# A change to a kernel

A Trainium2 kernel in raw Bass. Each change is traced through the code before it is run; then its result is given, and at the end why.

## The inputs

From the reference program:

~~~python
D_MODEL = 1024
BATCH = 1
SEQ = 512
DEPTH = 2
A_HEADS = 8
A_HEAD_DIM = 64
IDX_HEADS = 8
IDX_DIM = 64
TOPK_MAX = 256
B_HEADS = 8
Q_RANK = 256
KV_RANK = 128
NOPE_DIM = 64
ROPE_DIM = 32
V_DIM = 64
ROPE_THETA = 10000.0
NUM_BUCKETS = 32
MAX_DISTANCE = 128
D_FF = 2816
CONV_WIDTH = 3
Q_BLOCK = 128
LN_EPS = 1e-5
RMS_EPS = 1e-6
DEEPNORM_ALPHA = (2 * DEPTH) ** 0.25
DEEPNORM_BETA = (8 * DEPTH) ** -0.25
A_WIDTH = A_HEADS * A_HEAD_DIM
B_WIDTH = B_HEADS * V_DIM
SPLIT_SIZES = (A_WIDTH, A_WIDTH, A_WIDTH, IDX_HEADS * IDX_DIM, IDX_DIM, IDX_HEADS,
               Q_RANK, KV_RANK, ROPE_DIM, D_MODEL, D_MODEL)
IN_WIDTH = sum(SPLIT_SIZES)
CHUNK = 64
N_A_LAYERS = DEPTH // 2
N_B_LAYERS = DEPTH - N_A_LAYERS
RET_HEADS = 8
RET_QK_DIM = D_MODEL // RET_HEADS
RET_V_DIM = 2 * RET_QK_DIM
RET_QK_WIDTH = RET_HEADS * RET_QK_DIM
RET_WIDTH = RET_HEADS * RET_V_DIM
RET_IN_WIDTH = 2 * RET_QK_WIDTH + 2 * RET_WIDTH
DIFF_HEADS = 8
DIFF_V_DIM = 2 * DIFF_HEAD_DIM
EPS = 1e-6
def setup_inputs(seed=0):
    out = dict(first_inputs(seed))
    for name, value in second_inputs(seed + 1).items():
        if name != "x":
            out[name + "_2"] = value
    return out
def setup_inputs(seed=0):
    import zlib
    import numpy as np
    out = dict(_drawn_inputs(seed))
    spreads = {}
    factors = {'rel_bias': 8.0,
     'b_ada': 4.835,
     'q_norm_g': 8.0,
     'kv_norm_g': 8.0,
     'conv_b': 8.0,
     'kv_norm_2': 3.154,
     'lam_q2_2': 25.488,
     'lam_k2_2': 200.0,
     'sub_norm_b_2': 119.314,
     'lam_k1_2': 4.104}
    for name, (base, spread) in spreads.items():
        noise = np.random.default_rng([zlib.crc32(name.encode()), seed]).standard_normal(out[name].shape)
        drawn = base * np.exp(spread * noise) if base else spread * noise
        out[name] = jnp.asarray(drawn.astype(out[name].dtype))
    for name, factor in factors.items():
        out[name] = (out[name] * factor).astype(out[name].dtype)
    return out
~~~

## The kernel

This version passes the check below. Parts that the changes do not touch are left out, as marked.

~~~python
import math
from contextlib import ExitStack
import numpy as np
import concourse.bass as bass
from concourse import mybir
fp32 = mybir.dt.float32
fp32r = mybir.dt.float32r
bf16 = mybir.dt.bfloat16
i32 = mybir.dt.int32
ALU = mybir.AluOpType
ACT = mybir.ActivationFunctionType
P = 128
D = 1024
S = 512
DEPTH = 2
KD = D // P
NB = S // P
H = 8
HD = 64
# ... lines 20 to 27 left out
LAMBDA_INIT = 0.8 - 0.6 * math.exp(-0.3 * 1)
LN_EPS, RMS_EPS = 1e-5, 1e-6
SLOT = 2048
GSLOT = 11 * P
KB = 1024
# ... lines 33 to 37 left out
SLOT2_Q, SLOT2_V, SLOT2_GATE, SLOT2_OUTA, SLOT2_K2, SLOT2_V2, SLOT2_Q2, SLOT2_G2, SLOT2_OUTB, SLOTS2 = (
    0, 8, 16, 24, 32, 36, 40, 44, 48, 52)
TILE2_Q, TILE2_V, TILE2_GATE, TILE2_OUTA, TILE2_K2, TILE2_V2, TILE2_Q2, TILE2_G2, TILE2_OUTB, TILES2 = (
# ... lines 41 to 43 left out
Q_PRE, Q_POST, Q_KVN, Q_SUB, Q_LAM, NP2 = 0, 16, 32, 40, 41, 41 + 256
C_ID, C_ONE, C_MEAN, C_TRI, C_INV, C_SGN, C_LNE, C_RMSE, C_SEL, C_HALF, C_HOT, C_THR, NC = (
# ... lines 46 to 69 left out
    for at, half in ((D_RC, 64), (D_DC, 32)):
# ... lines 71 to 74 left out
    for at, half in ((D_SW1, 64), (D_SW2, 32)):
# ... lines 76 to 83 left out
def build(nc, a):
    ctx = ExitStack()
    with ctx:
        base = -(-nc.sbuf_base // 64) * 64
        def sb(name, shape, at, dt=fp32):
            return nc.alloc_sbuf_tensor_at(name, shape, dt, offset=base + int(at))
        def sem(name):
            return ctx.enter_context(nc.semaphore(name))
        x = sb("x", [P, KD, S], 0)
        w_raw = [sb(f"w_raw{i}", [P, SLOT], (16 + 8 * i) * KB) for i in range(2)]
        w_hi = [sb(f"w_hi{i}", [P, SLOT], (32 + 8 * i) * KB, fp32r) for i in range(2)]
        w_lo = [sb(f"w_lo{i}", [P, SLOT], (48 + 8 * i) * KB, fp32r) for i in range(2)]
        h_hi = sb("h_hi", [P, KD, S], 64 * KB, fp32r)
        h_lo = sb("h_lo", [P, KD, S], 80 * KB, fp32r)
        at = 96 * KB
        fixed = {}
        def keep(name, cols, dt=fp32):
            nonlocal at
            fixed[name] = sb(name, [P, cols], at, dt)
            at += -(-cols * 4 // 32) * 32
            return fixed[name]
        ck = keep("ck", C_SEL)
        rope = keep("rope", 2 * S)
# ... lines 107 to 109 left out
        par2 = keep("par2", NP2)
        mod = [keep(f"mod{i}", 48) for i in range(DEPTH)]
        csilu = keep("csilu", 8)
        iw_tok = keep("iw_tok", 32)
        nmax = keep("nmax", 64)
        esum = keep("esum", 64)
        rsum = keep("rsum", 64)
        top8 = keep("top8", 8)
        small = keep("small", 32)
# ... lines 119 to 124 stand in the diff
        ln_eps, rms_eps = ck[:, C_LNE:C_LNE + 1], ck[:, C_RMSE:C_RMSE + 1]
        gates = sb("gates", [P, KD, S], 109 * KB)
        gates_b = sb("gates_b", [P, KD, S], 141 * KB)
# ... lines 128 to 158 left out
        ht = [sb(f"ht{i}", [P, S], (187 + 2 * i) * KB) for i in range(2)]
        sq = [sb(f"sq{i}", [P, S], (191 + 2 * i) * KB) for i in range(2)]
        rstd = sb("rstd", [P, S], 195 * KB)
# ... lines 162 to 172 left out
        wb = [sb(f"wb{i}", [P, 2, 32], 157 * KB + 128 * i, bf16) for i in range(3)]
# ... lines 174 to 200 left out
        y2 = sb("y2", [P, KD, S], 141 * KB)
        rt2 = [sb(f"rt2{i}", [P, S], (201 + 2 * i) * KB) for i in range(2)]
        sqp = [sb(f"sqp{i}", [P, S], (64 + 2 * i) * KB) for i in range(2)]
        rstdp = sb("rstdp", [P, S], 68 * KB)
# ... lines 205 to 218 stand in the diff
        pos_loaded = sem("pos_loaded")
        w_full = [sem(f"w_full{i}") for i in range(2)]
        w_hi_done = sem("w_hi_done")
        w_ready = sem("w_ready")
        tile_done = sem("tile_done")
        tile_evac = sem("tile_evac")
# ... lines 225 to 247 left out
        h_ready = sem("h_ready")
# ... lines 249 to 265 left out
        logit = sem("logit")
# ... lines 267 to 270 left out
        o_evac = sem("o_evac")
        yt_done = sem("yt_done")
# ... lines 273 to 285 left out
        sq_ready = sem("sq_ready")
        sq_used = sem("sq_used")
# ... lines 288 to 300 left out
        x_ready = sem("x_ready")
# ... lines 302 to 318 left out
        r_var = sem("r_var")
        r_std = sem("r_std")
# ... lines 321 to 323 left out
        ry_mul = sem("ry_mul")
        ry_hi = sem("ry_hi")
        ry_lo = sem("ry_lo")
        lam_ready = sem("lam_ready")
        lam_exp = sem("lam_exp")
        wd_ready = sem("wd_ready")
# ... lines 330 to 335 stand in the diff
        def tdone(l, t):
            return TILE_PRE + l * TILES + t + 1
        def slot_no(l, m):
            return l * SLOTS + m
        def hidx(l, which):
            return 2 * l + which
        units = [(i, h) for i in range(NB) for h in range(H)]
        NU = len(units)
# ... lines 344 to 365 left out
        BIAS_BANKS = (2, 3, 6, 7)
# ... lines 367 to 369 left out
        def _(sp):
            sp.dma_start(posi[:, :], a["pos"]).then_inc(pos_loaded, 16)
            sp.dma_start(qposi[:, :], a["qpos"]).then_inc(pos_loaded, 16)
            sp.dma_start(selc[:, :], a["consts"][:, C_SEL:NC]).then_inc(loaded, 16)
# ... lines 374 to 467 left out
            sp.wait_ge(std_done, 2 * DEPTH)
            sp.dma_start(rope[:, :], tab[:, D_RC:D_DC]).then_inc(tab_loaded, 16)
            sp.dma_start(mean_w, tab[:, D_SW1:D_SW2]).then_inc(tab_loaded, 16)
            sp.wait_ge(x_ready, KD * 2 * DEPTH)
            for h in range(2):
                sp.dma_start(decay_first[h][:, :], tab[:, D_DEC + h * S:D_DEC + (h + 1) * S]).then_inc(dec0_loaded, 16)
            weights_loop(2, 2, SLOT2_OUTA, ws, 2)
            sp.wait_ge(tile_done, tdone(2, TILE2_OUTA - 1))
            sp.dma_start(decay[:, :, :], tab[:, D_DEC + 2 * S:ND].rearrange("p (h s) -> p h s", h=H - 2)
                         ).then_inc(dec_loaded, 16)
            sp.wait_ge(qk_ready, 2 + 16)
            sp.dma_start(rope[:, :], tab[:, D_DC:D_SW1]).then_inc(tab_loaded, 16)
# ... lines 480 to 489 stand in the diff
                for at in range(0, cols, 512):
                    part = slice(at, min(at + 512, cols))
                    ins = nc.gpsimd.tensor_tensor(w_lo[r][:, part], w_raw[r][:, part], w_hi[r][:, part].bitcast(fp32),
                                                  ALU.subtract)
                ins.then_inc(w_ready, 1)
            def lo(n, cols=SLOT):
                pool.wait_ge(w_hi_done, n + 1)
                lo_parts(n % 2, cols)
            def lo_loop(first, count, cols):
                with pool.Fori(0, count // 2) as it:
                    for s in range(2):
                        pool.wait_ge(w_hi_done, it * 2 + (first + s + 1))
                        lo_parts((first + s) % 2, cols)
            def norm_sub(l, which):
# ... lines 504 to 506 left out
                for f in range(3, KD):
                    if f == KD - 1:
                        pool.wait_ge(sq_used, KD * (k + 1))
                    nc.gpsimd.tensor_tensor(x[:, f, :], x[:, f, :], ht[0][:, :], ALU.subtract).then_inc(zs_ready, 1)
# ... lines 511 to 516 left out
            for l in range(DEPTH):
# ... lines 518 to 521 left out
                pool.wait_ge(w_ready, n + SLOT_UKV + 1)
# ... lines 523 to 530 left out
                lo(n + SLOT_UP + 1)
                lo_loop(n + SLOT_UP + 2, SLOT_DOWN - SLOT_UP - 2, SLOT)
                lo_loop(n + SLOT_DOWN, SLOTS - SLOT_DOWN, GSLOT)
                lo(n + SLOTS)
                norm_sub(l, 1)
                lo(n + SLOTS + 1)
            lo_loop(slot_no(2, 2), SLOT2_OUTA, SLOT)
            for U in range(NB * H):
                h, i = divmod(U, NB)
# ... lines 540 to 553 stand in the diff
                pe.wait_ge(w_ready, slot_no(l, m) + 1)
            def wait_bank(l, t, nbanks=4):
                pe.wait_ge(tile_evac, tdone(l, t - nbanks))
            def mm3(out, w, cols, xh, xl, first, last):
                nc.tensor.matmul(out, w[0][:, cols], xh, start=first, stop=False)
                nc.tensor.matmul(out, w[0][:, cols], xl, start=False, stop=False)
                return nc.tensor.matmul(out, w[1][:, cols], xh, start=False, stop=last)
            def split(l, m):
                r = slot_no(l, m) % 2
                return w_hi[r], w_lo[r]
            def tile(out, w, at, xh, xl, ks, k0=0, first=True, last=True):
                for k in range(ks):
                    ins = mm3(out, w, slice(at + k * P, at + (k + 1) * P), xh[:, k0 + k, :], xl[:, k0 + k, :],
                              first and k == 0, last and k == ks - 1)
                return ins
            def tiles_loop(l, m, t, slots, after_slot=None):
                n = slot_no(l, m)
                with pe.Fori(0, slots // 2) as it:
                    for s in range(2):
                        pe.wait_ge(w_ready, it * 2 + (n + s + 1))
                        for q in range(2):
                            tt = t + 2 * s + q
                            pe.wait_ge(tile_evac, it * 4 + tdone(l, tt - 4))
                            tile(banks[tt % 4][:, :], split(l, m + s), q * D, h_hi, h_lo, KD).then_inc(tile_done, 1)
# ... lines 578 to 584 left out
            def ada_group(first, halves, late, bank):
                pe.wait_ge(ada_used, 2 * (first + halves))
                part = first % 12 - 4 if first % 12 else 0
# ... lines 588 to 595 left out
            def bias_unit(i, G):
                n = (i + 1) * P
                bank = banks[BIAS_BANKS[G % 4]]
# ... lines 599 to 607 left out
            def ada_slot(k):
                half, s = divmod(k, 2)
# ... lines 610 to 702 left out
            def stat(w, bank, src, f, first=0):
                return nc.tensor.matmul(banks[bank][:, :], w, src, start=(f == first), stop=(f == KD - 1))
# ... lines 705 to 716 left out
            def norm_stats(l, which, f):
# ... lines 718 to 722 left out
                elif f == 7:
# ... lines 724 to 729 left out
                    for b in range(NB):
                        ins = nc.tensor.matmul(banks[6][:, b * P:(b + 1) * P], ln_tok[:, 8 + b:9 + b].broadcast_to([P, P]),
                                               ident, start=True, stop=True)
# ... lines 733 to 951 left out
            def squares(e):
                for f in range(KD):
                    pe.wait_ge(sq_ready, KD * (2 * DEPTH + e) + f + 1)
                    stat(ones, 4, sq[f % 2][:, :], f).then_inc(sq_used, 1)
# ... lines 956 to 978 left out
            def ret_transpose(U):
                pe.wait_ge(on_ready, U + 1)
                if U >= 2:
                    pe.wait_ge(ry_mul, U - 1)
# ... lines 983 to 996 left out
            pe.wait_ge(ry_lo, NB * H)
            def out_a(f, it=0):
                pe.wait_ge(w_ready, it * 2 + (slot_no(2, SLOT2_OUTA + f) + 1))
                pe.wait_ge(tile_evac, it * 2 + tdone(2, TILE2_OUTA + f - 2))
                tile(banks[f % 2][:, :], split(2, SLOT2_OUTA + f % 2), 0, y_hi, y_lo, 16).then_inc(tile_done, 1)
            e0 = KD * (2 * DEPTH + 1)
            out_a(0)
            out_a(1)
            pe.wait_ge(sq_ready, e0 + 1)
            stat(ones, 4, sqp[0][:, :], 0).then_inc(sq_used, 1)
            with pe.Fori(0, 3) as it:
                for q in range(2):
                    out_a(2 + q, it)
                    pe.wait_ge(sq_ready, it * 2 + (e0 + 2 + q))
                    nc.tensor.matmul(banks[4][:, :], ones, sqp[(1 + q) % 2][:, :], start=False, stop=False
# ... lines 1012 to 1018 stand in the diff
            def gate_step(tt, k):
                m, t = SLOT2_G2 + tt // 2, TILE2_G2 + tt
# ... lines 1021 to 1023 left out
                ins = mm3(banks[2 + tt % 2][:, :], split(2, m), slice((tt % 2) * D + k * P, (tt % 2) * D + (k + 1) * P),
                          h_hi[:, k, :], h_lo[:, k, :], k == 0, k == KD - 1)
                if k == KD - 1:
                    ins.then_inc(tile_done, 1)
            for k in range(KD):
# ... lines 1029 to 1035 stand in the diff
                    for c in range(2):
                        if t:
                            pe.wait_ge(logit, UB + 2 * (t - 1) + c + 1)
                        rows = slice(c * HD, (c + 1) * HD)
                        nc.tensor.matmul(banks[4 + c][:, 0:n], q2[rows, h, i * P:(i + 1) * P], k2[rows, h, 0:n],
                                         start=True, stop=True).then_inc(s_done, 1)
                if 2 <= t <= NU + 1:
# ... lines 1043 to 1045 left out
                    if u >= 2:
                        pe.wait_ge(pt_evac, UB + u - 1)
# ... lines 1048 to 1051 left out
                if 3 <= t <= NU + 2:
                    u = t - 3
                    i, h = units[u]
                    pe.wait_ge(pt_evac, UB + u + 1)
                    if u >= 2:
                        pe.wait_ge(o_evac, UB + u - 1)
                    for b in range(i + 1):
                        ins = nc.tensor.matmul(banks[u % 2][:, 0:P], PT2[u % 2][:, b * P:(b + 1) * P],
                                               v2[:, b, h * P:(h + 1) * P], start=(b == 0), stop=(b == i))
                    ins.then_inc(pv_done, 1)
# ... lines 1062 to 1095 stand in the diff
            act.sem_inc(tile_evac, TILE_PRE)
            n_act = 0
            def chain(ins):
                nonlocal n_act
                n_act += 1
                ins.then_inc(act_c, 1)
                act.wait_ge(act_c, n_act)
            def split_hi(l, m, cols=SLOT):
                n = slot_no(l, m)
                act.wait_ge(w_full[n % 2], 16 * (n // 2 + 1))
                A_(w_hi[n % 2][:, 0:cols], w_raw[n % 2][:, 0:cols], ACT.Copy).then_inc(w_hi_done, 1)
            def split_hi_loop(it, l, m):
                n = slot_no(l, m)
                act.wait_ge(w_full[n % 2], it * 16 + 16 * (n // 2 + 1))
                A_(w_hi[n % 2][:, :], w_raw[n % 2][:, :], ACT.Copy).then_inc(w_hi_done, 1)
# ... lines 1111 to 1133 left out
            for i, G in BIAS_UNITS:
# ... lines 1135 to 1137 left out
                if G in (10, 18, 23, 28):
                    half = (10, 18, 23, 28).index(G)
# ... lines 1140 to 1148 left out
            def evac(l, t, out, nb=4, **how):
                act.wait_ge(tile_done, tdone(l, t))
                return A_(out, banks[t % nb][:, :], how.pop("func", ACT.Copy), **how)
# ... lines 1152 to 1155 left out
            def softmax(l, kind):
# ... lines 1157 to 1159 left out
                for t in range(NU + 8):
                    tt = ended(kind, t - 1)
                    if tt is not None:
                        act.wait_ge(tile_done, tdone(l, BESIDE_TILE[kind] + tt))
                        if kind:
                            out, scale = (qa[:, tt, :], HD ** -0.5) if tt < 4 else (ka[:, tt - 4, :], 1.0)
# ... lines 1166 to 1168 left out
                    if t < NU:
# ... lines 1170 to 1172 left out
                        A_(L[t % 3][:, 0:n], L[t % 3][:, 0:n], ACT.Exp, bias=nmax[:, t:t + 1], scale=-1.0,
                           accum_out=esum[:, t:t + 1]).then_inc(exp_done, 1)
# ... lines 1175 to 1201 left out
            def norm_tail(l, which, split_after):
# ... lines 1203 to 1214 left out
                else:
                    for f in range(KD):
                        act.wait_ge(zn_ready, k * KD + f + 1)
                        A_(x[:, f, :], x[:, f, :], ACT.Identity, bias=par[l][:, P_LN2B + f:P_LN2B + f + 1],
                           scale=par[l][:, P_LN2G + f:P_LN2G + f + 1]).then_inc(x_ready, 1)
# ... lines 1220 to 1224 left out
            def rms_square(e, f, src, dst):
                if e in (0, 2):
                    act.wait_ge(x_ready, KD * (2 * DEPTH - 1 + e // 2) + f + 1)
                act.wait_ge(sq_used, KD * (2 * DEPTH + e) + f - 1)
                A_(dst[f % 2][:, :], src[:, f, :], ACT.Square).then_inc(sq_ready, 1)
# ... lines 1230 to 1357 left out
            def rms_squares(e, src, dst, out):
                for f in range(KD):
                    rms_square(e, f, src, dst)
                rms_root(e, out)
            def rms_root(e, out):
                act.wait_ge(sq_used, KD * (2 * DEPTH + e + 1))
                A_(out[:, :], banks[4][:, :], ACT.Sqrt, bias=rms_eps, scale=1.0 / D).then_inc(std_done, 1)
# ... lines 1365 to 1376 left out
            def values_loop(m, t, groups, dst, half):
                with act.Fori(0, groups) as it:
                    act.wait_ge(half_done, it + (DEPTH * HALVES + half + 1))
                    split_hi_loop(it, 2, m + 2)
                    for b in range(NB):
                        act.wait_ge(tile_done, it * 4 + tdone(2, t + b))
                        A_(dst[:, b, bass.ds(it * 512, 512)], banks[b][:, :], ACT.Copy).then_inc(tile_evac, 1)
# ... lines 1384 to 1398 left out
            def ret_hi(U):
                h, i = divmod(U, NB)
                act.wait_ge(ry_mul, U + 1)
                A_(y_hi[:, 2 * h:2 * h + 2, i * P:(i + 1) * P], yt[U % 2][:, :, :], ACT.Copy).then_inc(ry_hi, 1)
            for U in range(NB * H):
                p = U % 2
                act.wait_ge(r_var, U + 1)
                A_(bst[:, 32 + p:33 + p], bst[:, 16 + 2 * p + 1:18 + 2 * p], ACT.Sqrt, bias=rms_eps).then_inc(r_std, 1)
# ... lines 1407 to 1416 left out
            k0 = KD * (2 * DEPTH + 1)
            for f in range(KD):
                evac(2, TILE2_OUTA + f, y2[:, f, :], 2).then_inc(tile_evac, 1)
                split_hi(2, SLOT2_OUTA + f + 2)
                act.wait_ge(tile_evac, tdone(2, TILE2_OUTA + f))
# ... lines 1422 to 1428 stand in the diff
                act.wait_ge(half_done, DEPTH * HALVES + 4 + g + 1)
                split_hi(2, SLOT2_V2 + 2 * g + 2)
                if g == 1:
                    take_h(2, range(4))
                for b in range(NB):
                    evac(2, TILE2_V2 + 4 * g + b, v2[:, b, g * 512:(g + 1) * 512]).then_inc(tile_evac, 1)
                split_hi(2, SLOT2_V2 + 2 * g + 3)
            take_h(2, range(4, KD))
            raw_loop(SLOT2_Q2, TILE2_Q2, 4, q2)
# ... lines 1438 to 1444 stand in the diff
                    A_(g2[:, tt, :], banks[2 + tt % 2][:, :], ACT.Copy).then_inc(tile_evac, 1)
                    if tt % 2:
                        split_hi(2, SLOT2_G2 + tt // 2 + 2)
                    if tt == KD - 1:
                        act.wait_ge(tile_evac, tdone(2, TILE2_OUTB - 1))
                        A_(g2[:, :, :], g2[:, :, :], ACT.Silu).then_inc(g2_ready, 1)
                if t < NU:
                    n = (units[t][0] + 1) * P
                    for c in range(2):
                        act.wait_ge(logit, UB + 2 * t + c + 1)
                        e = EX[2 * (t % 2) + c]
                        A_(e[:, 0:n], e[:, 0:n], ACT.Exp, bias=nmax[:, 2 * t + c:2 * t + c + 1], scale=-1.0,
                           accum_out=esum[:, 2 * t + c:2 * t + c + 1]).then_inc(exp_done, 1)
                if 2 <= t <= NU + 1:
                    u = t - 2
                    n = (units[u][0] + 1) * P
                    act.wait_ge(t_done, UB + u + 1)
                    if u >= 2:
                        act.wait_ge(pv_done, UB + u - 1)
                    A_(PT2[u % 2][:, 0:n], banks[6 + u % 2][:, 0:n], ACT.Copy).then_inc(pt_evac, 1)
                if 4 <= t <= NU + 3:
                    u = t - 4
# ... lines 1467 to 1495 stand in the diff
            dve.sem_inc(u_ready, 1)
            dve.sem_inc(qk_ready, 2)
            n_dve = 0
            def chain(ins):
                nonlocal n_dve
                n_dve += 1
                ins.then_inc(dve_c, 1)
                dve.wait_ge(dve_c, n_dve)
# ... lines 1504 to 1510 left out
            V.tensor_scalar(qhalf[:, :], qpos[:, :], 0.5, None, ALU.add).then_inc(q_ready, 1)
# ... lines 1512 to 1646 left out
            def outputs(l, i):
                dve.wait_ge(yt_hi, aidx(l, 1) * NB + i + 1)
                at = (slice(None), slice(0, 4), slice(i * P, (i + 1) * P))
# ... lines 1650 to 1710 left out
            def affine(l, which):
                k = 2 * l + which
                g, b = (P_LN1G, P_LN1B) if which == 0 else (P_LN2G, P_LN2B)
                m, at = (mod[l], 24) if which == 0 else (mod[l + 1], 0)
# ... lines 1715 to 1922 left out
            def post_norm(e, std, tmp, gain):
                dve.wait_ge(std_done, 2 * DEPTH + e + 1)
                chain(V.reciprocal(std[:, :], std[:, :]))
                for f in range(KD):
                    chain(V.scalar_tensor_tensor(tmp[f % 2][:, :], y2[:, f, :], par2[:, gain + f:gain + f + 1], std[:, :],
                                                 ALU.mult, ALU.mult))
                    V.tensor_tensor(x[:, f, :], x[:, f, :], tmp[f % 2][:, :], ALU.add).then_inc(x_ready, 1)
# ... lines 1930 to 1946 left out
            def ret_gate(U):
                h, i = divmod(U, NB)
                at = (slice(None), slice(2 * h, 2 * h + 2), slice(i * P, (i + 1) * P))
                dve.wait_ge(rt_done, U + 1)
                if U >= 2:
                    dve.wait_ge(ry_lo, U - 1)
                V.tensor_tensor(yt[U % 2][:, :, :], banks[2 + U % 2][:, 0:256].rearrange("p (j q) -> p j q", j=2), gr[at],
                                ALU.mult).then_inc(ry_mul, 1)
            ret_weights(0)
            for U in range(NB * H):
# ... lines 1957 to 1961 left out
                V.bn_aggr(bst[:, 16 + 2 * p:18 + 2 * p], bst[:, 8 * p:8 * p + 6]).then_inc(r_var, 1)
                if U >= 3:
                    ret_gate(U - 3)
                dve.wait_ge(r_std, U + 1)
                chain(V.reciprocal(bst[:, 34 + p:35 + p], bst[:, 32 + p:33 + p]))
# ... lines 1967 to 1969 left out
                                       ALU.mult, ALU.mult).then_inc(r_inv, 1)
                if i == 1 and h + 1 < H:
                    ret_weights(h + 1)
# ... lines 1973 to 1978 stand in the diff
            rotate_loop(8, k2, TILE2_K2, 16)
            rms_h(2, Q_PRE + 8, None)
            rotate_loop(8, q2, TILE2_Q2, 24)
            for c in range(2):
                lq = par2[:, Q_LAM + 128 * c:Q_LAM + 128 * c + 64]
                lk = par2[:, Q_LAM + 128 * c + 64:Q_LAM + 128 * c + 128]
# ... lines 1985 to 1995 stand in the diff
                        dve.wait_ge(s_done, UB + 2 * t + c + 1)
                        if t >= 2:
                            dve.wait_ge(wd_ready, t - 1)
                        V.tensor_tensor_reduce(out=EX[2 * (t % 2) + c][:, 0:n], in0=banks[4 + c][:, 0:n],
                                               in1=causal[:, 512 - n:512], scale=-(HD ** -0.5), scalar=3.0e38, op0=ALU.add,
                                               op1=ALU.min, accum_out=nmax[:, 2 * t + c:2 * t + c + 1]).then_inc(logit, 1)
                if 1 <= t <= NU:
# ... lines 2003 to 2005 left out
                    dve.wait_ge(exp_done, UB + 2 * u + 2)
                    chain(V.reciprocal(ratio, esum[:, 2 * u + 1:2 * u + 2]))
                    chain(V.scalar_tensor_tensor(ratio, esum[:, 2 * u:2 * u + 1], small[:, 4:5], ratio, ALU.mult, ALU.mult))
                    if u >= 2:
                        dve.wait_ge(t_done, UB + u - 1)
                    V.scalar_tensor_tensor(PD[u % 2][:, 0:n], EX[2 * (u % 2) + 1][:, 0:n], ratio,
                                           EX[2 * (u % 2)][:, 0:n], ALU.mult, ALU.add).then_inc(wd_ready, 1)
                if 3 <= t <= NU + 2:
                    u = t - 3
                    i, h = units[u]
                    dve.wait_ge(pv_done, UB + u + 1)
# ... lines 2017 to 2051 stand in the diff
    import concourse.bacc as bacc
    from concourse.bass_utils import run_bass_kernel_spmd as run
    f = np.float32
    def cols(v, n):
        return np.asarray(v).reshape(n, P).T
    def tiles(w):
        k, m = w.shape
        return np.asarray(w).reshape(k // P, P, m // P, P).transpose(2, 1, 0, 3).reshape(m // P, P, k)
    def slots(t):
        n, _, k = t.shape
        return t.reshape(n // 2, 2, P, k).transpose(0, 2, 1, 3).reshape(n // 2, P, 2 * k)
    def moving(w):
        m = w.shape[1] // 512
        return np.asarray(w).reshape(2, 4, P, m, 512).transpose(3, 0, 2, 1, 4).reshape(2 * m, P, SLOT)
    stream, par, down, ukv, ada = [], [], [], [], []
    swap = np.arange(32) ^ 16
    for l in range(DEPTH):
        w = np.asarray(w_in[l])
        at = np.cumsum([0, 512, 512, 512, 512, 64, 8, 256, 128, 32, 1024, 1024])
# ... lines 2071 to 2083 left out
        ada.append(np.asarray(w_ada[l]).reshape(2, 4, P, 12, 512).transpose(3, 0, 2, 1, 4).reshape(24, P, SLOT))
# ... lines 2085 to 2088 left out
    wa = np.asarray(w_in_a_2[0])
    qk = wa[:, 0:2048].reshape(D, 2, H, P).transpose(0, 2, 1, 3).reshape(D, 2048)
    oa = tiles(w_out_a_2[0])
# ... lines 2092 to 2098 stand in the diff
        cols(sub_norm_b_2[0], 1), np.broadcast_to(lam, (P, 256))], axis=1)
    rel = np.asarray(rel_bias)
    before = np.concatenate([np.zeros((1, H), f), rel[:-1]])
    consts, consts2 = tables()
    pos = np.asarray(positions)[0]
# ... lines 2104 to 2110 stand in the diff
        "qpos": np.repeat(pos.reshape(P, 4).T, NBUCKET, axis=0),
        "par": np.stack(par), "par2": par2,
        "w_ada": np.concatenate(ada), "w_stream": np.stack(stream), "w_ukv": np.stack(ukv), "w_down": np.stack(down),
        "w_stream2": stream2,
    }
# ... lines 2116 to 2122 stand in the diff
~~~

## The check

Each version is built for the chip and then run in the instruction-level simulator with its race detector on. The run must end, and the outputs must be finite and agree with the reference within bounds. A version can fail by a data race, a semaphore race, a deadlock, NaN or inf, wrong values, a read of memory that it has not written, or a refusal by the build. The simulator fills memory that was never written with NaN and refuses most reads of bytes that still belong to an earlier tile.

## Change 1, to the kernel above

~~~diff
--- before.py
+++ after.py
@@ -119,6 +119,7 @@
         ln_gb = keep("ln_gb", 16)
         ln_ab = keep("ln_ab", 16)
         ln_tok = keep("ln_tok", 16)
+        fac = keep("fac", 64)
         assert at <= 109 * KB, at
         ident, ones, mean_w = ck[:, C_ID:C_ID + P], ck[:, C_ONE:C_ONE + P], ck[:, C_MEAN:C_MEAN + P]
         causal = ck[:, C_TRI:C_TRI + 512]
@@ -205,14 +206,21 @@
         tp = [sb(f"tp{i}", [P, S], (70 + 2 * i) * KB) for i in range(2)]
         k2 = sb("k2", [P, H, S], 109 * KB)
         q2 = sb("q2", [P, H, S], 125 * KB)
-        v2 = sb("v2", [P, NB, D], 157 * KB)
+        v2 = sb("v2", [P, NB, D], 141 * KB)
+        xt = sb("xt", [P, NB, D], 157 * KB)
         g2 = sb("g2", [P, H, S], 173 * KB)
         EX = [sb(f"EX{i}", [P, S], (189 + 2 * i) * KB) for i in range(4)]
         PD = [sb(f"PD{i}", [P, S], (197 + 2 * i) * KB) for i in range(2)]
-        O2 = [sb("O20", [P, D], 201 * KB), sb("O21", [P, D], 149 * KB)]
+        O2 = [sb("O20", [P, D], 201 * KB), sb("O21", [P, D], 4 * KB)]
         osq = sb("osq", [P, P], 205 * KB)
-        PT2 = [sb(f"PT2{i}", [P, S], (145 + 2 * i) * KB) for i in range(2)]
-        yd = [sb(f"yd{i}", [P, 512], (141 + 2 * i) * KB) for i in range(2)]
+        PT2 = [sb(f"PT2{i}", [P, S], 2 * i * KB) for i in range(2)]
+        yd = [sb(f"yd{i}", [P, 512], (8 + 2 * i) * KB) for i in range(2)]
+        gain_row = sb("gain_row", [P, D], 12 * KB)
+        yo_hi = sb("yo_hi", [P, KD, S], 125 * KB, fp32r)
+        yo_lo = sb("yo_lo", [P, KD, S], 173 * KB, fp32r)
+        wo = [sb(f"wo{i}", [P, SLOT], (64 + 8 * i) * KB, fp32r) for i in range(4)]
+        yg = [sb(f"yg{i}", [P, 512], (189 + 2 * i) * KB) for i in range(4)]
+        half_power, y_sq, y_var, y_inv = fac[:, 40:48], fac[:, 48:56], fac[:, 56:60], fac[:, 60:64]
         banks = [ctx.enter_context(nc.psum_tensor(f"bank{i}", [P, 512], fp32)) for i in range(8)]
         loaded = sem("loaded")
         x_loaded = sem("x_loaded")
@@ -330,6 +338,16 @@
         o_sq = sem("o_sq")
         o_norm = sem("o_norm")
         g2_ready = sem("g2_ready")
+        xt_done = sem("xt_done")
+        xt_copied = sem("xt_copied")
+        gain_loaded = sem("gain_loaded")
+        fac_ready = sem("fac_ready")
+        pool_c = sem("pool_chain")
+        y_squared = sem("y_squared")
+        yg_ready = sem("yg_ready")
+        y_summed = sem("y_summed")
+        y_scaled = sem("y_scaled")
+        y_out = sem("y_out")
         stored = sem("stored")
         bias_dram = nc.dram_tensor("bias_scratch", [S // 4, H, 4, S], fp32, kind="Internal").ap()
         TILE_PRE = 4
@@ -480,10 +498,13 @@
             sp.dma_start(mean_w, tab[:, D_SW2:D_BLK]).then_inc(tab_loaded, 16)
             sp.dma_start(causal, tab[:, D_BLK:D_DEC]).then_inc(tab_loaded, 16)
             weights_loop(2, SLOT2_OUTA + 2, SLOTS2 - SLOT2_OUTA - 2, ws, SLOT2_OUTA + 2)
-            for j in range(KD):
-                sp.wait_ge(x_ready, (2 * DEPTH + 1) * KD + j + 1)
-                sp.dma_start(a["out"][j], x[:, j, :]).then_inc(stored, 16)
-            sp.wait_ge(stored, 16 * KD)
+            sp.wait_ge(h_ready, KD * (hidx(2, 2) + 1))
+            sp.dma_start(gain_row[:, :], a["gain"]).then_inc(gain_loaded, 16)
+            for g in range(2 * NB):
+                at = slice(512 * (g % 2), 512 * (g % 2) + 512)
+                sp.wait_ge(y_out, g + 1)
+                sp.dma_start(a["out"][g // 2][:, at], xt[:, g // 2, at]).then_inc(stored, 16)
+            sp.wait_ge(stored, 16 * 2 * NB)
         @block.gpsimd
         def _(pool):
             def lo_parts(r, cols):
@@ -540,14 +561,50 @@
                 at = (slice(None), slice(2 * h, 2 * h + 2), slice(i * P, (i + 1) * P))
                 pool.wait_ge(ry_hi, U + 1)
                 nc.gpsimd.tensor_tensor(y_lo[at], yt[U % 2][:, :, :], y_hi[at].bitcast(fp32), ALU.subtract).then_inc(ry_lo, 1)
-            lo_loop(slot_no(2, SLOT2_OUTA + 2), SLOT2_OUTB - SLOT2_OUTA, SLOT)
-            for i in range(NB):
+            lo_loop(slot_no(2, SLOT2_OUTA + 2), SLOT2_OUTB - SLOT2_OUTA - 2, SLOT)
+            n_pool = 0
+            def chain(ins):
+                nonlocal n_pool
+                n_pool += 1
+                ins.then_inc(pool_c, 1)
+                pool.wait_ge(pool_c, n_pool)
+            def head_factors(i):
+                e0 = esum[:, 16 * i:16 * i + 16].rearrange("p (h c) -> p h c", c=2)[:, :, 0]
+                pool.wait_ge(o_sq, H * (i + 1))
+                chain(nc.gpsimd.tensor_tensor(fac[:, 32:40], e0, e0, ALU.mult))
+                chain(nc.gpsimd.tensor_tensor(fac[:, 32:40], small[:, 8 + 8 * (i % 2):16 + 8 * (i % 2)], fac[:, 32:40], ALU.add))
+                chain(nc.gpsimd.tensor_tensor(fac[:, 8 * i:8 * i + 8], fac[:, 32:40], half_power, ALU.pow))
+                pool.sem_inc(fac_ready, 1)
+            def out_lo(i):
                 for c in range(2):
                     at = (slice(None), slice(4 * c, 4 * c + 4), slice(i * P, (i + 1) * P))
                     pool.wait_ge(ry_hi, NB * H + 2 * i + c + 1)
-                    nc.gpsimd.tensor_tensor(h_lo[at], yd[c][:, :].rearrange("p (j q) -> p j q", j=4),
-                                            h_hi[at].bitcast(fp32), ALU.subtract).then_inc(ry_lo, 1)
-            lo_loop(slot_no(2, SLOT2_OUTB + 2), SLOTS2 - SLOT2_OUTB - 2, SLOT)
+                    nc.gpsimd.tensor_tensor(yo_lo[at], yd[c][:, :].rearrange("p (j q) -> p j q", j=4),
+                                            yo_hi[at].bitcast(fp32), ALU.subtract).then_inc(ry_lo, 1)
+            def out_weights(s):
+                n = slot_no(2, SLOT2_OUTB + s)
+                pool.wait_ge(w_hi_done, n + 1)
+                for at in range(0, SLOT, 512):
+                    part = slice(at, at + 512)
+                    ins = nc.gpsimd.tensor_tensor(wo[2 * s - 3][:, part], w_raw[n % 2][:, part],
+                                                  wo[2 * s - 4][:, part].bitcast(fp32), ALU.subtract)
+                ins.then_inc(w_ready, 1)
+            lo(slot_no(2, SLOT2_OUTB))
+            pool.wait_ge(lam_ready, 1)
+            head_factors(0)
+            lo(slot_no(2, SLOT2_OUTB + 1))
+            out_lo(0)
+            out_weights(2)
+            head_factors(1)
+            out_weights(3)
+            out_lo(1)
+            head_factors(2)
+            out_lo(2)
+            head_factors(3)
+            out_lo(3)
+            for i in range(NB):
+                pool.wait_ge(y_summed, i + 1)
+                nc.gpsimd.tensor_tensor(y_inv[:, i:i + 1], y_var[:, i:i + 1], half_power[:, 0:1], ALU.pow).then_inc(y_scaled, 1)
         @block.tensor
         def _(pe):
             def wait_slot(l, m):
@@ -1012,7 +1069,15 @@
                                      ).then_inc(sq_used, 1)
             pe.wait_ge(sq_ready, e0 + KD)
             stat(ones, 4, sqp[1][:, :], KD - 1).then_inc(sq_used, 1)
-            squares(2)
+            for f in range(KD):
+                pe.wait_ge(sq_ready, KD * (2 * DEPTH + 2) + f + 1)
+                stat(ones, 4, sq[f % 2][:, :], f).then_inc(sq_used, 1)
+                pe.wait_ge(x_ready, KD * 2 * DEPTH + f + 1)
+                if f >= 3:
+                    pe.wait_ge(xt_copied, f - 2)
+                for b in range(NB):
+                    ins = nc.tensor.transpose(banks[5 + f % 3][:, b * P:(b + 1) * P], x[:, f, b * P:(b + 1) * P], ident)
+                ins.then_inc(xt_done, 1)
             swap_loop(2, SLOT2_K2, TILE2_K2, 4, k2, 16, mean_w, 1, 5)
             values_loop(SLOT2_V2, TILE2_V2, 2)
             swap_loop(2, SLOT2_Q2, TILE2_Q2, 4, q2, 24, mean_w, 2, 5)
@@ -1029,7 +1094,40 @@
                 gate_step(0, k)
             pe.wait_ge(qk_ready, 2 + 32)
             UB = 2 * DEPTH * NU
-            for t in range(NU + 10):
+            OUT_BANK = (3, 4, 5, 6, 0, 1, 3, 4)
+            def out_step(g, k):
+                i, s = g // 2, 2 * (g % 2) + k // 4
+                tokens = slice(i * P, (i + 1) * P)
+                if k % 4 == 0:
+                    wait_slot(2, SLOT2_OUTB + s)
+                    pe.wait_ge(ry_lo, NB * H + 2 * i + k // 4 + 1)
+                if k == 0 and g in (1, 2):
+                    pe.wait_ge(logit, UB + 2 * NU)
+                if k == 0 and g in (4, 5):
+                    pe.wait_ge(o_evac, UB + NU - 5 + g)
+                if k == 0 and g >= 6:
+                    pe.wait_ge(y_squared, g - 5)
+                    pe.wait_ge(yg_ready, g - 5)
+                w = split(2, SLOT2_OUTB + s) if s < 2 else (wo[2 * s - 4], wo[2 * s - 3])
+                at = slice((k % 4) * 512, (k % 4) * 512 + 512)
+                ins = mm3(banks[OUT_BANK[g]][:, :], (yo_hi[:, k, tokens], yo_lo[:, k, tokens]), slice(0, P),
+                          w[0][:, at], w[1][:, at], k == 0, k == KD - 1)
+                if k == KD - 1:
+                    ins.then_inc(tile_done, 1)
+            def out_turn(i, c):
+                bank = 7 if i == NB - 1 and c else 2
+                pe.wait_ge(o_norm, i + 1)
+                if i == 0 and c == 0:
+                    pe.wait_ge(tile_evac, tdone(2, TILE2_OUTB - 1))
+                if bank == 2 and i + c:
+                    pe.wait_ge(ry_mul, NB * H + 2 * i + c)
+                for j in range(4):
+                    ins = nc.tensor.transpose(banks[bank][:, j * P:(j + 1) * P],
+                                              O2[i % 2][:, (4 * c + j) * P:(4 * c + j + 1) * P], ident)
+                ins.then_inc(yt_done, 1)
+            out_steps = [(g, k) for g in range(2 * NB) for k in range(KD)]
+            taken = 0
+            for t in range(NU + 3):
                 if t < NU:
                     i, h = units[t]
                     n = (i + 1) * P
@@ -1062,34 +1160,16 @@
                 if t < len(BESIDE[3]):
                     for tt, k in BESIDE[3][t]:
                         gate_step(tt, k)
-                if t >= 9 and (t - 9) % H == H - 1:
-                    i = (t - 9) // H
-                    pe.wait_ge(o_norm, i + 1)
-                    if i == 0:
-                        pe.wait_ge(tile_evac, tdone(2, TILE2_OUTB - 1))
-                    for c in range(2):
-                        if i:
-                            pe.wait_ge(ry_mul, NB * H + 2 * (i - 1) + c + 1)
-                        for j in range(4):
-                            ins = nc.tensor.transpose(banks[2 + c][:, j * P:(j + 1) * P],
-                                                      O2[i % 2][:, (4 * c + j) * P:(4 * c + j + 1) * P], ident)
-                        ins.then_inc(yt_done, 1)
-            e0 = KD * (2 * DEPTH + 3)
-            for f in range(KD):
-                if f % 2 == 0:
-                    wait_slot(2, SLOT2_OUTB + f // 2)
-                wait_bank(2, TILE2_OUTB + f, 2)
-                for half in range(2):
-                    if f == 0:
-                        pe.wait_ge(ry_lo, NB * H + 2 * NB - 1 + half)
-                    ins = tile(banks[f % 2][:, :], split(2, SLOT2_OUTB + f // 2), (f % 2) * D + 512 * half, h_hi, h_lo, 4,
-                               4 * half, half == 0, half == 1)
-                ins.then_inc(tile_done, 1)
-                if f:
-                    pe.wait_ge(sq_ready, e0 + f)
-                    stat(ones, 4, sq[(f - 1) % 2][:, :], f - 1).then_inc(sq_used, 1)
-            pe.wait_ge(sq_ready, e0 + KD)
-            stat(ones, 4, sq[1][:, :], KD - 1).then_inc(sq_used, 1)
+                if t >= 2 * H and t % H < 2:
+                    out_turn(t // H - 2, t % H)
+                for _ in range(1 if 20 <= t < 28 else 2 if t in (NU, NU + 1) else 0):
+                    out_step(*out_steps[taken])
+                    taken += 1
+            for g, k in out_steps[taken:]:
+                if (g, k) == (2, 4):
+                    out_turn(NB - 1, 0)
+                    out_turn(NB - 1, 1)
+                out_step(g, k)
         @block.scalar
         def _(act):
             A_ = nc.scalar.activation
@@ -1422,7 +1502,16 @@
                 act.wait_ge(sq_used, k0 + f - 1)
                 A_(sqp[f % 2][:, :], y2[:, f, :], ACT.Square).then_inc(sq_ready, 1)
             rms_root(1, rstdp)
-            rms_squares(2, x, sq, rstd)
+            def xt_copy(f):
+                act.wait_ge(xt_done, f + 1)
+                A_(xt[:, :, f * P:(f + 1) * P], banks[5 + f % 3][:, :].rearrange("p (b q) -> p b q", b=NB), ACT.Copy
+                   ).then_inc(xt_copied, 1)
+            for f in range(KD):
+                rms_square(2, f, x, sq)
+                if f:
+                    xt_copy(f - 1)
+            rms_root(2, rstd)
+            xt_copy(KD - 1)
             take_h(1)
             raw_loop(SLOT2_K2, TILE2_K2, 4, k2)
             for g in range(2):
@@ -1438,7 +1527,17 @@
             act.wait_ge(lam_ready, 1)
             A_(small[:, 2:4], small[:, 0:2], ACT.Exp).then_inc(lam_exp, 1)
             UB = 2 * DEPTH * NU
-            for t in range(NU + 11):
+            def out_square(g):
+                act.wait_ge(tile_done, tdone(2, TILE2_OUTB + g))
+                if g >= 2:
+                    act.wait_ge(y_squared, g - 1)
+                A_(rope[:, S * (g % 2):S * (g % 2) + S], banks[(3, 4, 5, 6, 0, 1, 3, 4)[g]][:, :], ACT.Square, scale=1.0 / 32,
+                   accum_out=y_sq[:, g:g + 1]).then_inc(y_squared, 1)
+            def out_hi(i, c):
+                act.wait_ge(ry_mul, NB * H + 2 * i + c + 1)
+                A_(yo_hi[:, 4 * c:4 * c + 4, i * P:(i + 1) * P],
+                   yd[c][:, :].rearrange("p (j q) -> p j q", j=4), ACT.Copy).then_inc(ry_hi, 1)
+            for t in range(NU + 4):
                 tt = 0 if t == 0 else ended(3, t - 1)
                 if tt is not None:
                     act.wait_ge(tile_done, tdone(2, TILE2_G2 + tt))
@@ -1467,29 +1566,25 @@
                     i, h = units[u]
                     act.wait_ge(o_evac, UB + u + 1)
                     if h == 0 and i >= 2:
-                        act.wait_ge(r_var, NB * H + i - 1)
+                        act.wait_ge(fac_ready, i - 1)
                     if u:
                         act.wait_ge(o_sq, u)
-                    A_(osq[:, :], O2[i % 2][:, h * P:(h + 1) * P], ACT.Square,
+                    A_(osq[:, :], O2[i % 2][:, h * P:(h + 1) * P], ACT.Square, scale=(P * RMS_EPS) ** -0.5,
                        accum_out=small[:, 8 + 8 * (i % 2) + h:9 + 8 * (i % 2) + h]).then_inc(o_sq, 1)
-                    if h == H - 1:
-                        act.wait_ge(r_var, NB * H + i + 1)
-                        A_(small[:, 24:32], small[:, 24:32], ACT.Sqrt, bias=rms_eps, scale=1.0 / P).then_inc(r_std, 1)
-                if t >= 10 and (t - 10) % H == H - 1:
-                    i = (t - 10) // H
-                    for c in range(2):
-                        act.wait_ge(ry_mul, NB * H + 2 * i + c + 1)
-                        A_(h_hi[:, 4 * c:4 * c + 4, i * P:(i + 1) * P],
-                           yd[c][:, :].rearrange("p (j q) -> p j q", j=4), ACT.Copy).then_inc(ry_hi, 1)
-            k0 = KD * (2 * DEPTH + 3)
-            for f in range(KD):
-                evac(2, TILE2_OUTB + f, y2[:, f, :], 2).then_inc(tile_evac, 1)
-                if f % 2 and SLOT2_OUTB + f // 2 + 2 < SLOTS2:
-                    split_hi(2, SLOT2_OUTB + f // 2 + 2)
-                act.wait_ge(tile_evac, tdone(2, TILE2_OUTB + f))
-                act.wait_ge(sq_used, k0 + f - 1)
-                A_(sq[f % 2][:, :], y2[:, f, :], ACT.Square).then_inc(sq_ready, 1)
-            rms_root(3, rstd)
+                if t >= 2 * H + 2 and (t - 2) % H < 2:
+                    out_hi((t - 2) // H - 2, (t - 2) % H)
+                if t in (18, 22):
+                    m = SLOT2_OUTB + (2 if t == 18 else 3)
+                    n = slot_no(2, m)
+                    act.wait_ge(w_full[n % 2], 16 * (n // 2 + 1))
+                    A_(wo[0 if t == 18 else 2][:, :], w_raw[n % 2][:, :], ACT.Copy).then_inc(w_hi_done, 1)
+                if t == 29:
+                    out_square(0)
+            out_square(1)
+            out_hi(NB - 1, 0)
+            out_hi(NB - 1, 1)
+            for g in range(2, 2 * NB):
+                out_square(g)
         @block.vector
         def _(dve):
             V = nc.vector
@@ -1973,6 +2068,7 @@
             ret_gate(NB * H - 3)
             ret_gate(NB * H - 2)
             ret_gate(NB * H - 1)
+            V.memset(half_power, -0.5)
             post_norm(1, rstdp, tp, Q_POST)
             rms_h(1, Q_KVN, 2)
             dve.wait_ge(tab_loaded, 16 * 5)
@@ -1985,11 +2081,27 @@
                 ins = V.tensor_tensor_reduce(out=osq[:, 64 * c:64 * c + 64], in0=lq, in1=lk, scale=1.0, scalar=0.0, op0=ALU.mult,
                                              op1=ALU.add, accum_out=small[:, c:c + 1])
             ins.then_inc(lam_ready, 1)
+            chain(V.tensor_scalar(small[:, 5:6], par2[:, Q_SUB:Q_SUB + 1], (1.0 - LAMBDA_INIT) * RMS_EPS ** -0.5, None, ALU.mult))
             dve.wait_ge(lam_exp, 1)
             chain(V.tensor_tensor(small[:, 4:5], small[:, 2:3], small[:, 3:4], ALU.subtract))
             chain(V.tensor_scalar(small[:, 4:5], small[:, 4:5], LAMBDA_INIT, -1.0, ALU.add, ALU.mult))
             UB = 2 * DEPTH * NU
-            for t in range(NU + 11):
+            def head_norm(i):
+                o = O2[i % 2][:, :].rearrange("p (h d) -> p h d", h=H)
+                dve.wait_ge(fac_ready, i + 1)
+                V.tensor_tensor(o, o, fac[:, 8 * i:8 * i + 8].rearrange("p (h o) -> p h o", o=1).broadcast_to([P, H, P]),
+                                ALU.mult).then_inc(o_norm, 1)
+            def out_gate(i, c):
+                at = (slice(None), slice(4 * c, 4 * c + 4), slice(i * P, (i + 1) * P))
+                if i == 0 and c == 0:
+                    dve.wait_ge(g2_ready, 1)
+                if i:
+                    dve.wait_ge(ry_lo, NB * H + 2 * (i - 1) + c + 1)
+                dve.wait_ge(yt_done, 2 * DEPTH * NB + 2 * i + c + 1)
+                V.scalar_tensor_tensor(yd[c][:, :].rearrange("p (j q) -> p j q", j=4),
+                                       banks[7 if i == NB - 1 and c else 2][:, :].rearrange("p (j q) -> p j q", j=4),
+                                       small[:, 5:6], g2[at], ALU.mult, ALU.mult).then_inc(ry_mul, 1)
+            for t in range(NU + 3):
                 if t < NU:
                     n = (units[t][0] + 1) * P
                     for c in range(2):
@@ -2017,35 +2129,29 @@
                     if h == 0 and i >= 2:
                         dve.wait_ge(yt_done, 2 * DEPTH * NB + 2 * (i - 1))
                     V.tensor_copy(O2[i % 2][:, h * P:(h + 1) * P], banks[u % 2][:, 0:P]).then_inc(o_evac, 1)
-                if t >= 5 and (t - 5) % H == H - 1:
-                    i = (t - 5) // H
-                    r0 = rsum[:, 16 * i:16 * i + 16].rearrange("p (h c) -> p h c", c=2)[:, :, 0]
-                    e0 = esum[:, 16 * i:16 * i + 16].rearrange("p (h c) -> p h c", c=2)[:, :, 0]
-                    ssq = small[:, 8 + 8 * (i % 2):16 + 8 * (i % 2)]
-                    ms = small[:, 24:32]
-                    chain(V.reciprocal(r0, e0))
-                    dve.wait_ge(o_sq, H * (i + 1))
-                    chain(V.tensor_tensor(ms, ssq, r0, ALU.mult))
-                    V.tensor_tensor(ms, ms, r0, ALU.mult).then_inc(r_var, 1)
-                    dve.wait_ge(r_std, NB * H + i + 1)
-                    chain(V.reciprocal(ms, ms))
-                    chain(V.scalar_tensor_tensor(ms, ms, 1.0 - LAMBDA_INIT, r0, ALU.mult, ALU.mult))
-                    o = O2[i % 2][:, :].rearrange("p (h d) -> p h d", h=H)
-                    V.tensor_tensor(o, o, ms.rearrange("p (h o) -> p h o", o=1).broadcast_to([P, H, P]), ALU.mult
-                                    ).then_inc(o_norm, 1)
-                if t >= 10 and (t - 10) % H == H - 1:
-                    i = (t - 10) // H
-                    if i == 0:
-                        dve.wait_ge(g2_ready, 1)
-                    for c in range(2):
-                        at = (slice(None), slice(4 * c, 4 * c + 4), slice(i * P, (i + 1) * P))
-                        if i:
-                            dve.wait_ge(ry_lo, NB * H + 2 * (i - 1) + c + 1)
-                        dve.wait_ge(yt_done, 2 * DEPTH * NB + 2 * i + c + 1)
-                        V.scalar_tensor_tensor(yd[c][:, :].rearrange("p (j q) -> p j q", j=4),
-                                               banks[2 + c][:, :].rearrange("p (j q) -> p j q", j=4),
-                                               par2[:, Q_SUB:Q_SUB + 1], g2[at], ALU.mult, ALU.mult).then_inc(ry_mul, 1)
-            post_norm(3, rstd, ht, Q_POST + 8)
+                if t >= 13 and (t - 13) % H == 0:
+                    head_norm((t - 13) // H)
+                if t >= 2 * H + 1 and (t - 1) % H < 2:
+                    out_gate((t - 1) // H - 2, (t - 1) % H)
+            head_norm(NB - 1)
+            out_gate(NB - 1, 0)
+            out_gate(NB - 1, 1)
+            dve.wait_ge(gain_loaded, 16)
+            for i in range(NB):
+                for c in range(2):
+                    g = 2 * i + c
+                    dve.wait_ge(y_squared, g + 1)
+                    if c:
+                        V.scalar_tensor_tensor(y_var[:, i:i + 1], y_sq[:, g - 1:g], RMS_EPS, y_sq[:, g:g + 1], ALU.add, ALU.add
+                                               ).then_inc(y_summed, 1)
+                    V.tensor_tensor(yg[g % 4][:, :], banks[(3, 4, 5, 6, 0, 1, 3, 4)[g]][:, :], gain_row[:, 512 * c:512 * c + 512],
+                                    ALU.mult).then_inc(yg_ready, 1)
+                dve.wait_ge(yg_ready, 2 * i + 2)
+                dve.wait_ge(y_scaled, i + 1)
+                for c in range(2):
+                    o = xt[:, i, 512 * c:512 * c + 512]
+                    V.scalar_tensor_tensor(o, yg[(2 * i + c) % 4][:, :], y_inv[:, i:i + 1], o, ALU.mult, ALU.add
+                                           ).then_inc(y_out, 1)
 def kernel(x, c, positions, rel_bias, w_ada, b_ada, w_in, q_norm_g, w_uq, kv_norm_g, w_ukv, w_branch_a, w_branch_b,
            w_out, ln1_g, ln1_b, w_up, conv_w, conv_b, w_down, ln2_g, ln2_b, pre_norm_2, post_norm_2, w_in_a_2,
            w_out_a_2, kv_norm_2, w_kv_2, w_in_b_2, lam_q1_2, lam_k1_2, lam_q2_2, lam_k2_2, sub_norm_b_2, w_out_b_2):
@@ -2092,7 +2198,7 @@
     wk, wb = np.asarray(w_kv_2), np.asarray(w_in_b_2[0])
     stream2 = np.concatenate([
         slots(tiles(qk)), moving(wa[:, 2048:4096]), slots(tiles(wa[:, 4096:])), oa,
-        slots(tiles(wk[:, 0:1024])), moving(wk[:, 1024:]), slots(tiles(wb)), slots(tiles(w_out_b_2[0]))])
+        slots(tiles(wk[:, 0:1024])), moving(wk[:, 1024:]), slots(tiles(wb)), moving(np.asarray(w_out_b_2[0]))])
     lam = np.concatenate([lam_q1_2[0], lam_k1_2[0], lam_q2_2[0], lam_k2_2[0]])
     par2 = np.concatenate([
         *[cols(pre_norm_2[l], 8) for l in range(2)], *[cols(post_norm_2[l], 8) for l in range(2)], cols(kv_norm_2, 8),
@@ -2104,7 +2210,7 @@
     arrays = {
         "x": np.asarray(x)[0].T.reshape(KD, P, S).transpose(1, 0, 2),
         "c": cols(c[0], 8),
-        "consts": consts, "consts2": consts2,
+        "consts": consts, "consts2": consts2, "gain": np.broadcast_to(np.asarray(post_norm_2[1]), (P, D)),
         "rel": np.concatenate([np.tile(np.concatenate([rel, before], axis=1), (4, 1)),
                                np.tile(np.repeat(rel[-1], 4), 4)[:, None]], axis=1),
         "pos": np.broadcast_to(pos, (P, S)),
@@ -2116,7 +2222,7 @@
     arrays = {k: np.ascontiguousarray(v) for k, v in arrays.items()}
     nc = bacc.Bacc("TRN2", target_bir_lowering=False, num_devices=1)
     args = {k: nc.dram_tensor(k, v.shape, mybir.dt.from_np(v.dtype), kind="ExternalInput").ap() for k, v in arrays.items()}
-    args["out"] = nc.dram_tensor("out", (KD, P, S), fp32, kind="ExternalOutput").ap()
+    args["out"] = nc.dram_tensor("out", (NB, P, D), fp32, kind="ExternalOutput").ap()
     build(nc, args)
     r = run(nc, [arrays], core_ids=[0])
-    return r.results[0]["out"].reshape(D, S).T.reshape(1, S, D)
+    return r.results[0]["out"].reshape(1, S, D)
~~~

### Trace

1. Hunks in order.
- `fac`, 64 columns, joins the fixed area under `assert at <= 109 * KB`.
- `v2` moves to 141 KB. `xt` takes 157 KB. `PT2`, `O21`, `yd` and `gain_row` take 0–16 KB (on `x`). `yo_hi` lies on `q2`, `yo_lo` on `g2`, `wo` on `h_hi`/`h_lo`, `yg` on `EX`.
- Ten semaphores are added.
- SP loads the gain and stores eight pieces of `xt`.
- Pool gets `head_factors`, `out_lo`, `out_weights` and the final pow.
- PE transposes `x` into banks 5–7, and runs `out_step` (banks 3,4,5,6,0,1,3,4) and `out_turn` (banks 2, 7).
- ACT gets `xt_copy`, `out_square`, `out_hi` and the `wo` copies.
- DVE gets `half_power`, `small[:, 5:6]`, `head_norm`, `out_gate` and the tail.
- The host packs `w_out_b_2` with `moving`, adds `gain`, and changes the output shape.

2. Space. `fac` adds 256 bytes. The value of `C_SEL` and the `keep` line of `par` are left out, so the total below 109 KB cannot be formed. `gain_row` ends at 16 KB, where `w_raw` starts; `xt` ends at 173 KB, where `g2` starts; `wo[3]` ends at 96 KB.

3. Transposes of `x`. Trip f waits for `x_ready` 32+f+1, and from f=3 for `xt_copied` f-2, which covers the copy of f-3 from the same bank. ACT does square f, then `xt_copy(f - 1)`. For f=3, PE needs copy 0, which ACT issues after square 1; for f=7 it needs copy 4, issued after square 5. No cycle. The later swap matmuls follow raw tiles that ACT evacuates after `xt_copy(KD - 1)`. `xt` is written only after PE has run past every `out_a`, so matmul reads from the retention phase are over.

4. Does `v2` at 141 KB meet a live `y2`? `post_norm(1)` reads `y2` before each `x_ready`, and ACT waits for all eight before it reaches the V2 evacuations. Closed by `rms_square`'s wait on `x_ready`.

5. Overlays on `x`. PE has transposed `x` before `xt_copy`, and DVE's `rms_h(2, ...)` precedes its loop. `PT2` follows `t_done`, which follows DVE's `wd_ready`. `O21` and `yd` are DVE's own writes, behind its waits for `pv_done` and `yt_done`, which follow DVE's `wd_ready` and `o_norm`. SP waits for `h_ready` 8·7=56, the end of `rms_h(2)`, before `gain_row`. DVE waits for `gain_loaded` 16 before reading it.

6. Weight slots. `lo_loop` now covers 22 slots, 26–47. `lo(48)` and `lo(49)` follow, then `out_weights(2)` and `(3)`, so `w_ready` still rises once per slot. ACT splits 48 and 49 after gates 5 and 7, and 50 and 51 at t=18 and t=22 into `wo[0]` and `wo[2]`. Could a gate still read `h_hi` when `wo[0]` is written? At t=18 `out_hi(0, 0)` comes first. It waits for `ry_mul`, behind `out_turn(0, 0)`, which waits for `tile_evac` of the last gate. Closed. Slots 48/49 stay in `w_hi`/`w_lo` because 50/51 never write there.

7. Pool's fixed order against the loops. `head_factors(0)` needs `o_sq` 8 (ACT t=11) behind `lo(48)`. DVE stops for it at the end of t=13, after giving logit 13. ACT evacuates gates at the head of a trip, so the split of slot 48 does not need DVE beyond that point. The exact trip of gate 5 lies in left-out `BESIDE`, but all gates must end by PE's t=16 turn. Even if gate 5 ended at PE t=14, ACT's trip 13 and PE's trip 14 use only DVE work already issued.

8. Next blocks. `out_lo(0)` follows ACT t=18, 19. `head_factors(1)` needs `o_sq` 16 at ACT t=19 and serves DVE t=21. `out_lo(1)` needs ACT t=26, 27; `head_factors(2)` needs `o_sq` 24 at t=27 and serves DVE t=29. `out_lo(2)` needs ACT t=34, 35, whose gates are DVE t=33, 34. `head_factors(3)` then frees `head_norm(3)` after DVE's loop. ACT's next wait, `out_square(1)`, needs only g=1, which PE finishes before the last `out_turn`. No cycle.

9. PE turns. t=16, 17, 24, 25, 32, 33 give blocks 0–2. At t=17 the turn waits for `ry_mul` 32+1, given by DVE's `out_gate(0, 0)` at t=17, after PE issued that trip's scores and PV. DVE t=19 overwrites `O20` after `yt_done` base+2. The last turn uses bank 2 after `ry_mul` 32+6, and bank 7 after the `pt_evac` that PE itself awaited for u=31.

10. Output banks. t=20–27 runs g=0 on bank 3, free since the last gate evacuation. t=32, 33 runs g=1, k=0..3, on bank 4 after `logit` UB+64; g=2 uses bank 5 likewise. g=3 uses bank 6 after u=30's `pt_evac`. g=4 waits for `o_evac` UB+31 (bank 0), g=5 for UB+32 (bank 1). g=6 and g=7 wait for `y_squared` and `yg_ready` 1 and 2. DVE reads a bank only after ACT's `y_squared`, so the two readers do not collide, a pairing the Trainium skill's PSUM page names as an error.

11. `yo` overlays. `yo_hi` for block i, heads 4c..4c+3, replaces `q2` columns whose scores preceded the turn in PE's queue; the Trainium skill's TensorE page says matmuls complete in program order. `yo_lo[at]` replaces exactly the `g2[at]` already consumed by that gate. `yd[c]` is rewritten after `ry_lo` of the previous block, whose Pool subtraction itself followed ACT's copy.

12. Head norm arithmetic. The unnormalised head is O2 = e0·o. The accumulator holds ssq/(P·eps); adding e0² and raising to -0.5 leaves a missing eps^-0.5, supplied by `small[:, 5:6]` with the 0.2-type gain `1.0 - LAMBDA_INIT`. The gain is per head dimension, the partition after the transpose. Is column 5 free? Visible uses are 0–4 and 8–31; `ratio`'s line is left out. `ssq` reuse for i=2, 3 waits for `fac_ready` i-1.

13. Output arithmetic. `moving` makes slot 2·half+part; `s = 2 * (g % 2) + k // 4` selects it and `k % 4` its 512 columns. Stationary `yo[:, k, tokens]` is [128,128], moving is [128,512], both fp32r. Square with scale 1/32 sums to the mean over 1024; eps is added once in `y_var`. The result is gain·y·inv + `xt`, and `xt[:, b, f*P:]` is token-major, matching `reshape(1, S, D)`.

14. First writers and legality. `half_power` is set by DVE before `lam_ready`, which Pool awaits. `y_sq`, `y_var` and `y_inv` each have a semaphore before their read. `rope` serves as scratch after the rotations; `yg` replaces `EX` after DVE's own `PD` reads. Pool's operands are all SBUF. Whether `ALU.pow` is accepted in a two-tensor Pool instruction the Trainium skill does not say; it remains the uncertain operand.

15. Stores. DVE raises `y_out` in order g=0..7; SP waits for g+1 and finally 128. No waiter for `r_var` or `r_std` is left in the softmax part.

16. Weighing. No failure follows from the printed lines. The riskiest access is `wo` on `h_hi`, closed by `out_hi(0, 0)`'s wait before the copy at t=18. What remains open is the fixed-area total, `ratio`'s column and pow on Pool. The forecast is a pass.

Verdict before the run: it passes the check (chance of passing: 77 in 100).

### Result

The version passed the check. It also gave the right result on a Trainium2 chip.

## Why change 1 passed

A near version failed with a data race:

~~~text
PsumBankConflict: PSUM bank conflict (core 0): DVE READ(bank4) and the earlier Activation READ(bank4) both use PSUM bank 4, partitions 0-31, and nothing orders them: the earlier instruction is Activation instruction #1413 and engine DVE is only synchronized with Activation instructions through #1412.
Prior Instruction I-14097 : ACT Activation wait:S[tile_done]>=350 out=[dt.float32@rope_59_set:[[1024, 128], [1, 512]], dt.float32@fac_75_set+49:[[64, 128], [1, 1]]] in=[dt.float32@bank4_set:[[512, 128], [1, 512]], 0, 0.03125, 0] func=ActivationFunctionType.Square  update:S[y_squared]++1
[cut]
~~~

From that version to this one:

~~~diff
--- before.py
+++ after.py
@@ -1530,5 +1530,7 @@
             def out_square(g):
                 act.wait_ge(tile_done, tdone(2, TILE2_OUTB + g))
-                A_(rope[:, 0:S], banks[(3, 4, 5, 6, 0, 1, 3, 4)[g]][:, :], ACT.Square, scale=1.0 / 32,
+                if g >= 2:
+                    act.wait_ge(y_squared, g - 1)
+                A_(rope[:, S * (g % 2):S * (g % 2) + S], banks[(3, 4, 5, 6, 0, 1, 3, 4)[g]][:, :], ACT.Square, scale=1.0 / 32,
                    accum_out=y_sq[:, g:g + 1]).then_inc(y_squared, 1)
             def out_hi(i, c):
@@ -2139,10 +2141,10 @@
                 for c in range(2):
                     g = 2 * i + c
-                    dve.wait_ge(tile_done, tdone(2, TILE2_OUTB + g))
+                    dve.wait_ge(y_squared, g + 1)
+                    if c:
+                        V.scalar_tensor_tensor(y_var[:, i:i + 1], y_sq[:, g - 1:g], RMS_EPS, y_sq[:, g:g + 1], ALU.add, ALU.add
+                                               ).then_inc(y_summed, 1)
                     V.tensor_tensor(yg[g % 4][:, :], banks[(3, 4, 5, 6, 0, 1, 3, 4)[g]][:, :], gain_row[:, 512 * c:512 * c + 512],
                                     ALU.mult).then_inc(yg_ready, 1)
-                dve.wait_ge(y_squared, 2 * i + 2)
-                V.scalar_tensor_tensor(y_var[:, i:i + 1], y_sq[:, 2 * i:2 * i + 1], RMS_EPS, y_sq[:, 2 * i + 1:2 * i + 2], ALU.add,
-                                       ALU.add).then_inc(y_summed, 1)
                 dve.wait_ge(yg_ready, 2 * i + 2)
                 dve.wait_ge(y_scaled, i + 1)
~~~

The change could most easily have broken where ACT and DVE both read each output bank: `out_square` squares it, and DVE multiplies the same bank by `gain_row`. The rule is the skill's PSUM page: two engines may not access one bank and quadrant at once, read against read included. The message applies the same rule.

What keeps it is `dve.wait_ge(y_squared, g + 1)` before DVE's `V.tensor_tensor`. `y_squared` is raised by the Square itself, so it marks that instruction's completion.

The near version had `dve.wait_ge(tile_done, tdone(2, TILE2_OUTB + g))` there. That orders DVE behind the matmuls but not behind ACT, which waits on the same `tile_done`. Its `y_squared` wait came only after both bank reads of a block.

The message names ACT's Square on bank 4 writing `fac` column 49. `y_sq` starts at column 48, so this is g=1, and `OUT_BANK[1]` is 4. DVE was synchronized through #1412 while the Square was #1413. The DVE instruction's text is cut, so its being the gain multiply for g=1 is likely; that line makes the only printed DVE reads of bank 4 after the loop, and its other one, g=7, comes after the near version's `y_squared` wait for block 0, which covers this Square.

PE's refill of banks 3 and 4 (g=6 and 7) waits for both readers, through `y_squared` and `yg_ready` at `g - 5`.

The trace in hindsight. The forecast was right, and step 10 decided it: "DVE reads a bank only after ACT's `y_squared`" is the line that the near version lacks.

False in step 12: "0.2-type gain". `LAMBDA_INIT` is 0.8 − 0.6·exp(−0.3), about 0.356, so the factor is about 0.644. Also "8–31": the changed code's printed uses of `small` from column 8 end at 23; `small[:, 24:32]` stands only in removed lines. Neither touches the finding.

False in step 7: "Even if gate 5 ended at PE t=14". By `ended(3, t - 1)` ACT would evacuate that gate only at t=15, after its t=14 Exp, which waits for a logit that DVE gives only past `head_norm(0)`, and that in turn waits for `lo(48)`: a deadlock. Gate 5 has to end by PE t=13, which the pass shows it does.

Step 7 rested partly on `BESIDE`, whose contents are left out; step 5's `rms_h(2)` count, step 2's total and step 12's `ratio` column also meet left-out lines.

The pass and the chip run settle step 14's doubt about `ALU.pow` on Pool, step 2's space and step 12's column for this build.

To carry over. When a change makes ScalarE and VectorE both read the same quadrant of a PSUM bank that a matmul filled, check that one waits for the other's completion; both waiting for the matmul leaves their reads unordered.
